# Sigmoids for the silu branches, the forget gate and the output gates moved from the vector engine to ScalarE as Exp/Ln/Exp, with the lower-bound table kept as a logarithm

A Trainium2 kernel in raw Bass, reviewed for correctness before it was run.

## The reference

~~~python
import jax
import jax.numpy as jnp
from jax import lax
import numpy as np
D_MODEL = 1024
BATCH = 1
SEQ = 1024
DEPTH = 1
DEC_BATCH = 8
DEC_SEQ = 16
PAST_LEN = 512
CHUNK = 64
SB_HEADS = 8
SB_HEAD_DIM = 64
SB_WIDTH = SB_HEADS * SB_HEAD_DIM
SB_Q_BLOCK = 128
HG_HEADS = 4
HG_KEY_DIM = 128
HG_VAL_DIM = 128
HG_KEY_WIDTH = HG_HEADS * HG_KEY_DIM
HG_VAL_WIDTH = HG_HEADS * HG_VAL_DIM
HG_BLOCK = 16
NORM_EPS = 1e-6
IN_SIZES = (SB_WIDTH, SB_WIDTH, SB_WIDTH, SB_WIDTH,
            HG_KEY_WIDTH, HG_KEY_WIDTH, HG_VAL_WIDTH, HG_VAL_WIDTH,
            D_MODEL, D_MODEL)
IN_WIDTH = sum(IN_SIZES)
kernel_name = 'stickbreak_hgrn2_streaming_step'
def rms_norm(x, g):
    xf = x.astype(jnp.float32)
    y = xf * lax.rsqrt(jnp.mean(xf * xf, axis=-1, keepdims=True) + NORM_EPS)
    return (y * g.astype(jnp.float32)).astype(x.dtype)
def stick_breaking_block(q, k, v, q_pos, k_pos):
    z = jnp.einsum('bthd,bshd->bhts', q.astype(jnp.float32), k.astype(jnp.float32)) * (SB_HEAD_DIM ** -0.5)
    mask = k_pos[None, :] < q_pos[:, None]
    log_fail = jnp.where(mask, jax.nn.log_sigmoid(-z), 0.0)
    after = lax.cumsum(log_fail, axis=3, reverse=True) - log_fail
    a = jnp.where(mask, jnp.exp(jax.nn.log_sigmoid(z) + after), 0.0)
    return jnp.einsum('bhts,bshd->bthd', a, v.astype(jnp.float32))
def stick_breaking_prompt(q, k, v):
    B, T, H, Dh = q.shape
    nq = T // SB_Q_BLOCK
    qb = q.reshape(B, nq, SB_Q_BLOCK, H, Dh).transpose(1, 0, 2, 3, 4)
    k_pos = jnp.arange(T)
    starts = jnp.arange(nq) * SB_Q_BLOCK
    def one_block(args):
        qi, s0 = args
        return stick_breaking_block(qi, k, v, s0 + jnp.arange(SB_Q_BLOCK), k_pos)
    o = lax.map(one_block, (qb, starts))
    return o.transpose(1, 0, 2, 3, 4).reshape(B, T, H, Dh)
def stick_breaking_cached(q, k, v, cache_k, cache_v):
    T = q.shape[1]
    P = cache_k.shape[1]
    k_all = jnp.concatenate([cache_k.astype(k.dtype), k], axis=1)
    v_all = jnp.concatenate([cache_v.astype(v.dtype), v], axis=1)
    return stick_breaking_block(q, k_all, v_all, P + jnp.arange(T), jnp.arange(P + T))
def hgrn2_chunkwise(q, log_f, v, s0):
    B, T, H, _ = q.shape
    pad = (-T) % HG_BLOCK
    if pad:
        widths = ((0, 0), (0, pad), (0, 0), (0, 0))
        q, log_f, v = jnp.pad(q, widths), jnp.pad(log_f, widths), jnp.pad(v, widths)
    n = (T + pad) // HG_BLOCK
    def to_blocks(a):
        return a.reshape(B, n, HG_BLOCK, H, a.shape[-1]).transpose(1, 0, 2, 3, 4)
    tril = jnp.tril(jnp.ones((HG_BLOCK, HG_BLOCK), dtype=bool))
    def step(S, blk):
        qb, lfb, vb = blk
        b = jnp.cumsum(lfb, axis=1)
        kb = -jnp.expm1(lfb)
        b_end = b[:, -1:]
        q_dec = qb * jnp.exp(b)
        k_inv = kb * jnp.exp(-b)
        att = jnp.where(tril, jnp.einsum('bthc,bshc->bhts', q_dec, k_inv), 0.0)
        o = jnp.einsum('bhts,bshv->bthv', att, vb) + jnp.einsum('bthc,bhcv->bthv', q_dec, S)
        k_end = kb * jnp.exp(b_end - b)
        S_new = jnp.exp(b_end[:, 0])[..., None] * S + jnp.einsum('bshc,bshv->bhcv', k_end, vb)
        return S_new, o
    S_fin, o = lax.scan(step, s0, (to_blocks(q), to_blocks(log_f), to_blocks(v)))
    o = o.transpose(1, 0, 2, 3, 4).reshape(B, T + pad, H, HG_VAL_DIM)[:, :T]
    return o, S_fin
def trunk_layer(x, cache_k, cache_v, s0, g_pre, w_in, b_gate, lb, hg_norm_g,
                w_branch_a, w_branch_b, w_out, g_post):
    B, T, _ = x.shape
    xn = rms_norm(x, g_pre)
    h = xn @ w_in
    points = np.cumsum(IN_SIZES)[:-1].tolist()
    sb_q, sb_k, sb_v, sb_z, hg_q, hg_f, hg_i, hg_z, gate_a, gate_b = jnp.split(h, points, axis=-1)
    b_a, b_b = jnp.split(b_gate, 2, axis=-1)
    q = sb_q.reshape(B, T, SB_HEADS, SB_HEAD_DIM)
    k = sb_k.reshape(B, T, SB_HEADS, SB_HEAD_DIM)
    v = sb_v.reshape(B, T, SB_HEADS, SB_HEAD_DIM)
    if cache_k is None:
        o_sb = stick_breaking_prompt(q, k, v)
    else:
        o_sb = stick_breaking_cached(q, k, v, cache_k, cache_v)
    f = lb + (1.0 - lb) * jax.nn.sigmoid(hg_f.astype(jnp.float32))
    log_f = jnp.log(f).reshape(B, T, HG_HEADS, HG_KEY_DIM)
    s_init = jnp.zeros((B, HG_HEADS, HG_KEY_DIM, HG_VAL_DIM), jnp.float32) if s0 is None else s0.astype(jnp.float32)
    o_hg, S_new = hgrn2_chunkwise(hg_q.astype(jnp.float32).reshape(B, T, HG_HEADS, HG_KEY_DIM), log_f,
                                  hg_i.astype(jnp.float32).reshape(B, T, HG_HEADS, HG_VAL_DIM), s_init)
    o_hg = rms_norm(o_hg, hg_norm_g)
    u_a = (o_sb.reshape(B, T, SB_WIDTH) * jax.nn.silu(sb_z)) @ w_branch_a
    u_b = (o_hg.reshape(B, T, HG_VAL_WIDTH) * jax.nn.silu(hg_z)) @ w_branch_b
    merged = jax.nn.sigmoid(gate_a + b_a) * u_a + jax.nn.sigmoid(gate_b + b_b) * u_b
    y = (x.astype(jnp.float32) + rms_norm((merged @ w_out).astype(jnp.float32), g_post)).astype(x.dtype)
    s_dtype = x.dtype if s0 is None else s0.dtype
    return y, k, v, S_new.astype(s_dtype)
def setup_inputs(seed: int = 0) -> dict:
    key = jax.random.key(seed)
    ks = jax.random.split(key, 16)
    f32 = jnp.float32
    nrm = lambda k, shape: jax.random.normal(k, shape, f32)
    return {
        'x_prompt': nrm(ks[0], (BATCH, SEQ, D_MODEL)),
        'x_sample': nrm(ks[1], (DEC_BATCH, DEC_SEQ, D_MODEL)),
        'cache_sb_k': nrm(ks[2], (DEPTH, DEC_BATCH, PAST_LEN, SB_HEADS, SB_HEAD_DIM)),
        'cache_sb_v': nrm(ks[3], (DEPTH, DEC_BATCH, PAST_LEN, SB_HEADS, SB_HEAD_DIM)),
        'state_hgrn': 0.5 * nrm(ks[4], (DEPTH, DEC_BATCH, HG_HEADS, HG_KEY_DIM, HG_VAL_DIM)),
        'g_pre': 1.0 + 0.02 * nrm(ks[5], (DEPTH, D_MODEL)),
        'w_in': nrm(ks[6], (DEPTH, D_MODEL, IN_WIDTH)) * D_MODEL ** -0.5,
        'b_gate': 0.02 * nrm(ks[7], (DEPTH, 2 * D_MODEL)),
        'hg_lb_raw': 0.1 * nrm(ks[8], (DEPTH + 1, HG_KEY_WIDTH)),
        'hg_norm_g': 1.0 + 0.02 * nrm(ks[9], (DEPTH, HG_HEADS, HG_VAL_DIM)),
        'w_branch_a': nrm(ks[10], (DEPTH, SB_WIDTH, D_MODEL)) * SB_WIDTH ** -0.5,
        'w_branch_b': nrm(ks[11], (DEPTH, HG_VAL_WIDTH, D_MODEL)) * HG_VAL_WIDTH ** -0.5,
        'w_out': nrm(ks[12], (DEPTH, D_MODEL, D_MODEL)) * D_MODEL ** -0.5,
        'g_post': 1.0 + 0.02 * nrm(ks[13], (DEPTH, D_MODEL)),
    }
def reference(x_prompt, x_sample, cache_sb_k, cache_sb_v, state_hgrn, g_pre, w_in, b_gate,
              hg_lb_raw, hg_norm_g, w_branch_a, w_branch_b, w_out, g_post):
    lb_all = jnp.cumsum(jax.nn.softmax(hg_lb_raw.astype(jnp.float32), axis=0), axis=0)
    y_p, y_s = x_prompt, x_sample
    kp_l, vp_l, sp_l, ks_l, vs_l, ss_l = [], [], [], [], [], []
    for l in range(DEPTH):
        y_p, kp, vp, sp = trunk_layer(y_p, None, None, None, g_pre[l], w_in[l], b_gate[l], lb_all[l],
                                      hg_norm_g[l], w_branch_a[l], w_branch_b[l], w_out[l], g_post[l])
        y_s, ksm, vsm, ssm = trunk_layer(y_s, cache_sb_k[l], cache_sb_v[l], state_hgrn[l], g_pre[l], w_in[l],
                                         b_gate[l], lb_all[l], hg_norm_g[l], w_branch_a[l], w_branch_b[l],
                                         w_out[l], g_post[l])
        kp_l.append(kp); vp_l.append(vp); sp_l.append(sp)
        ks_l.append(ksm); vs_l.append(vsm); ss_l.append(ssm)
    new_k_prompt = jnp.stack(kp_l)
    new_v_prompt = jnp.stack(vp_l)
    new_state_prompt = jnp.stack(sp_l)
    new_k_sample = jnp.stack(ks_l)
    new_v_sample = jnp.stack(vs_l)
    new_state_sample = jnp.stack(ss_l)
    return (y_p, y_s, new_k_prompt, new_v_prompt, new_state_prompt, new_k_sample, new_v_sample, new_state_sample)
_drawn_inputs = setup_inputs
def setup_inputs(seed=0):
    import zlib
    import numpy as np
    out = dict(_drawn_inputs(seed))
    spreads = {}
    factors = {}
    for name, (base, spread) in spreads.items():
        noise = np.random.default_rng([zlib.crc32(name.encode()), seed]).standard_normal(out[name].shape)
        drawn = base * np.exp(spread * noise) if base else spread * noise
        out[name] = jnp.asarray(drawn.astype(out[name].dtype))
    for name, factor in factors.items():
        out[name] = (out[name] * factor).astype(out[name].dtype)
    return out
~~~

## The kernel before

This version passed the check below.

Parts that the change does not touch are left out, as marked.

~~~python
from contextlib import ExitStack
import numpy as np
import concourse.bass as bass
from concourse import mybir
F32 = mybir.dt.float32
F32R = mybir.dt.float32r
ALU = mybir.AluOpType
ACT = mybir.ActivationFunctionType
P = 128
D = 1024
SEQ, STREAMS, DSEQ, PAST = 1024, 8, 16, 512
TOK = SEQ + STREAMS * DSEQ
WIN = 384
NW = TOK // WIN
KT_N = D // P
PAIRS = 4
DH = 64
QW = 512
NS = 24
PIECES = 3
EPS = 1e-6
BIG = 3.0e38
BLK = 32
NBLK = SEQ // BLK
NT = TOK // P
# ... lines 26 to 35 left out
STEPS = attention_steps()
# ... lines 37 to 45 left out
DIAGS = diagonals_until(NS - 1)
def sums_until(n):
    return sum(STEPS[i][1] > 0 for i in range(n + 1))
SUMS = sums_until(NS - 1)
# ... lines 50 to 57 left out
B_STEPS = NS + 2
B_PIECES = spread([max(QW - first_col(n), 200) if n < NS else 300 for n in range(B_STEPS)], 12 * PIECES)
A_STEPS = 3 + NT + 3
A_PIECES = spread([4, 4, 4] + [2] * (A_STEPS - 3), 12 * PIECES)
# ... lines 62 to 78 left out
X_USE_MS = (7, 10, 11)
MS_STEP = (6, 10, 11)
GROUPS = ((0, 4), (4, 8), (8, 9))
def build(nc, xT, wch, ckT, cv, st, c1, c2, yT, okT, ov, osp, oss, spill):
    with ExitStack() as ctx:
        off = [0]
        base = nc.sbuf_base + (-nc.sbuf_base) % 32
        arena = ctx.enter_context(nc.sbuf_tensor("arena", [P, (nc.sbuf_usable_end - base) // 4 - 16], F32))
# ... lines 87 to 96 left out
        def sem(name):
            return ctx.enter_context(nc.semaphore(name))
# ... lines 99 to 136 left out
        E = [take(f"E{i}", [P, QW])[0] for i in range(2)]
        SPb = [take(f"SP{i}", [P, QW])[0] for i in range(3)]
        SUM = [[take(f"SUM{h}{i}", [P, QW])[0] for i in range(2)] for h in range(2)]
# ... lines 140 to 143 left out
        EK = at("EK", [P, TOK], F32, bt_o + 13312)
        EQ = at("EQ", [P, TOK], F32, bt_o + 17920)
# ... lines 146 to 160 left out
        bank = [ctx.enter_context(nc.psum_tensor(f"bank{i}", [P, 512], F32)) for i in range(8)]
        CH, Z, OB, TB, XB = bank[0:2], bank[2:5], bank[5], bank[6], bank[7]
        UA, UB = (bank[2], bank[4]), (bank[3], bank[5])
# ... lines 164 to 375 left out
        def _(pe):
# ... lines 377 to 398 left out
            def transpose_window(n, idx, src):
# ... lines 400 to 403 left out
                i.then_inc(s_tr, 1)
            def turn_attention(pp, w12):
                c, w = divmod(w12, 3)
                if c == 2:
# ... lines 408 to 424 left out
            for p in range(PAIRS):
                recurrence_over(pe, p - 1)
                late = []
                for n in range(B_STEPS):
                    if n < NS:
                        wd, j, h = STEPS[n]
                        c0, t = first_col(n), NS * p + n
                        if n == 0:
                            pe.wait_ge(s_ev, win_of(8 * p if p else 0) + 6)
                        need(pe, s_a, t - 2)
                        nc.tensor.matmul(Z[n % 3][:, c0:QW], kT[DH * h:DH * h + DH, j * P:(j + 1) * P],
# ... lines 436 to 476 left out
                for m in range(A_STEPS):
# ... lines 478 to 515 left out
                    if m >= 3:
                        c = m - 3
                        if c < NT:
# ... lines 519 to 521 left out
                            if c >= 7:
                                pe.wait_ge(s_hl, 3 * p + 1)
                            nc.tensor.transpose(XB[:, 0:P], lf[:, c * P:(c + 1) * P], ident).then_inc(s_kt, 1)
                            pe.wait_ge(s_hqd, p + 1)
                            pe.wait_ge(s_hki, p + 1)
# ... lines 527 to 635 left out
                    y_square_sum(n - 1)
            y_square_sum(3 * KT_N - 1)
        @block.scalar
        def _(act):
            def evacuate(n, dst, waits):
                for s, v in waits:
                    need(act, s, v)
                act.wait_ge(s_win, n + 1)
                nc.scalar.activation(dst, CH[n % 2][:, 0:WIN], ACT.Copy).then_inc(s_ev, 1)
            def tmp_free(idx):
                pair, r = divmod(idx - 2, 12)
                if idx < 2:
                    return
                half, r = divmod(r, 6)
                act.wait_ge(s_silu if r >= 3 else s_tr, 6 * pair + 3 * half + r % 3 + 1)
            def exp_and_copy(n, idx, dst, waits):
                tmp_free(idx)
                act.wait_ge(s_win, n + 1)
                nc.scalar.activation(tmpT[idx % 2][:, :], CH[n % 2][:, 0:WIN], ACT.Exp, scale=-1.0).then_inc(s_ex, 1)
                evacuate(n, dst, waits)
            def window_attention(pp, w12):
                c, w = divmod(w12, 3)
                n = win_of(8 * pp if pp else 0) + w12
                cols = slice(w * WIN, (w + 1) * WIN)
                copies = (s_cp, 5 * pp)
                if c == 0:
                    for s, v in ((s_qk, NS * pp), copies):
                        need(act, s, v)
                    act.wait_ge(s_win, n + 1)
                    nc.scalar.activation(qT[:, cols], CH[n % 2][:, 0:WIN], ACT.Copy, scale=DH ** -0.5).then_inc(s_ev, 1)
                elif c == 1:
                    evacuate(n, kT[:, cols], ((s_qk, NS * pp), copies, (s_kout, 16 * pp)))
                elif c == 2:
                    tmp_free(12 * pp + w)
                    evacuate(n, tmpT[(12 * pp + w) % 2][:, :], ())
                else:
                    exp_and_copy(n, 12 * pp + 3 + w, zA[:, cols], (copies, (s_spA, 32 * pp)))
            def window_recurrence(p, w12):
                c, w = divmod(w12, 3)
                n = win_of(4 + 8 * p) + w12
                cols = slice(w * WIN, (w + 1) * WIN)
                if c == 0:
                    evacuate(n, hq[:, cols], ((s_h3, NT * p),))
                elif c == 1:
                    need(act, s_at, NT * p)
                    need(act, s_hke, 2 * p)
                    act.wait_ge(s_win, n + 1)
                    nc.scalar.activation(kb[:, cols], CH[n % 2][:, 0:WIN], ACT.Exp).then_inc(s_ev, 1)
                elif c == 2:
                    tmp_free(12 * p + 6 + w)
                    evacuate(n, tmpT[(12 * p + 6 + w) % 2][:, :], ())
                else:
                    exp_and_copy(n, 12 * p + 9 + w, zB[:, cols], ((s_spB, 16 * p),))
            def forget_log(p, w):
                act.wait_ge(s_f, 3 * p + w + 1)
                need(act, s_kt, NT * p)
                nc.scalar.activation(lf[:, w * WIN:(w + 1) * WIN], kb[:, w * WIN:(w + 1) * WIN], ACT.Ln,
                                     scale=-1.0, bias=1.0).then_inc(s_lf, 1)
            def window_gate(dm, kind, w):
                n = win_of(32 + 2 * dm + kind) + w if dm < 2 else GATE_W0 + 6 * (dm - 2) + 3 * kind + w
                dst = slots[dm] if kind == 0 else slots[gate_b_slot(dm)]
                if w == 0:
                    gate_slot_free(dm, kind)
                act.wait_ge(s_win, n + 1)
                nc.scalar.activation(dst[:, w * WIN:(w + 1) * WIN], CH[n % 2][:, 0:WIN], ACT.Exp, scale=-1.0,
                                     bias=ngate[:, 8 * kind + dm:8 * kind + dm + 1]).then_inc(s_ev, 1)
            def gate_slot_free(dm, kind):
                if dm < 2:
                    act.wait_ge(s_qk, NS * PAIRS)
                    act.wait_ge(s_av, NS * PAIRS)
                    act.wait_ge(s_cp, 5 * PAIRS)
                    act.wait_ge(s_kout, 16 * PAIRS)
                    act.wait_ge(s_vout, 16 * PAIRS)
                    act.wait_ge(s_spA, 16 * (2 * PAIRS - 1))
                elif kind == 0:
                    act.wait_ge(s_gl, 8)
                    if dm == 7:
                        act.wait_ge(s_mg, 3 * 6)
                else:
                    act.wait_ge(s_mg, 3 * (dm - 1 if dm < 7 else 7))
            act.wait_ge(s_c, 32)
            act.wait_ge(s_lb, 3)
            nc.scalar.activation(lbv[:, 1:3, :], lbv[:, 1:3, :], ACT.Exp).then_inc(s_lbe, 1)
            for w in range(NW):
                for k in range(KT_N):
                    n = KT_N * w + k
                    if k == 0:
                        act.wait_ge(s_x[w % 2], 16 * (w // 2 + 1))
                    need(act, s_xms, n - 3)
                    nc.scalar.activation(xsq[n % 4][:, :], xw[w % 2][:, k, :], ACT.Square).then_inc(s_xsq, 1)
                act.wait_ge(s_xms, KT_N * (w + 1))
                need(act, s_xn, KT_N * w)
                nc.scalar.activation(xrs[:, 0:WIN], Z[w][:, 0:WIN], ACT.Ln, scale=-1.0 / D, bias=eps_col).then_inc(s_xln, 1)
                act.wait_ge(s_xln, w + 1)
                nc.scalar.activation(xrs[:, 0:WIN], xrs[:, 0:WIN], ACT.Exp, scale=-0.5).then_inc(s_xrs, 1)
                for k in range(KT_N):
                    act.wait_ge(s_xn, KT_N * w + k + 1)
                    nc.scalar.activation(xh[:, k, w * WIN:(w + 1) * WIN], xw[w % 2][:, k, :], ACT.Copy).then_inc(s_xhi, 1)
            for w12 in range(12):
                window_attention(0, w12)
            for p in range(PAIRS):
                recurrence_over(act, p - 1)
                late = []
                for n in range(B_STEPS):
                    if n < NS:
                        c0, t = first_col(n), NS * p + n
                        act.wait_ge(s_qk, t + 1)
                        need(act, s_sp, t - 1)
                        nc.scalar.activation(E[n % 2][:, c0:QW], Z[n % 3][:, c0:QW], ACT.Exp).then_inc(s_E, 1)
                        act.wait_ge(s_E, t + 1)
                        nc.scalar.activation(E[n % 2][:, c0:QW], E[n % 2][:, c0:QW], ACT.Ln, bias=1.0).then_inc(s_L, 1)
                    if 1 <= n <= NS:
                        m = n - 1
                        c0, t = first_col(m), NS * p + m
                        act.wait_ge(s_cum, t + 1)
                        need(act, s_av, t - 1)
                        nc.scalar.activation(Aw[m % 2][:, c0:QW], Z[m % 3][:, c0:QW], ACT.Exp).then_inc(s_a, 1)
                    for c, w in late:
                        if c == 1:
                            forget_log(p, w)
                    late = []
                    for w12 in ended(B_PIECES[n]):
                        window_recurrence(p, w12)
                        late.append(divmod(w12, 3))
                attention_over(act, p)
                for m in range(A_STEPS):
                    if m == 0:
                        for r, (bk, lo, n) in enumerate(((Z[2], 4, 1), (Z[1], 2, 2), (Z[0], 0, 2))):
                            e = Es[:, lo:lo + n, :].rearrange("s j c -> s (j c)")
                            act.wait_ge(s_zs, 3 * p + r + 1)
                            nc.scalar.activation(e, bk[:, 0:256 * n], ACT.Exp).then_inc(s_Es, 1)
                            act.wait_ge(s_Es, 3 * p + r + 1)
                            nc.scalar.activation(e, e, ACT.Ln, bias=1.0).then_inc(s_Ls, 1)
                        act.wait_ge(s_ge, 2 * (p + 1))
                        nc.scalar.activation(gg[:, :], be[:, :], ACT.Exp).then_inc(s_EX, 1)
                        nc.scalar.activation(em[:, :], bm[:, NBLK:], ACT.Exp).then_inc(s_EX, 1)
                        act.wait_ge(s_A, 2 * (p + 1))
                        nc.scalar.activation(EK[:, :], lf[:, :], ACT.Exp, scale=-1.0).then_inc(s_EX, 1)
                        nc.scalar.activation(EQ[:, :], lf[:, :], ACT.Exp).then_inc(s_EX, 1)
                    if m == 1:
                        act.wait_ge(s_sps, 3 * (p + 1))
                        for r, (bk, lo, n) in enumerate(((Z[2], 4, 1), (Z[1], 2, 2), (Z[0], 0, 2))):
                            act.wait_ge(s_cs, 3 * p + r + 1)
                            nc.scalar.activation(Es[:, lo:lo + n, :].rearrange("s j c -> s (j c)"), bk[:, 0:256 * n],
                                                 ACT.Exp).then_inc(s_as, 1)
                    if m >= 3:
                        c = m - 3
# ... lines 783 to 786 left out
                        for g in range(3):
                            if c == MS_STEP[g]:
                                n = P * (GROUPS[g][1] - GROUPS[g][0])
                                act.wait_ge(s_hm, 3 * p + g + 1)
                                need(act, s_hg1, 3 * p + g)
                                nc.scalar.activation(hrs[:, 0:n], XB[:, 0:n], ACT.Ln, scale=-1.0 / P, bias=eps_col).then_inc(s_hl, 1)
                                act.wait_ge(s_hl, 3 * p + g + 1)
                                nc.scalar.activation(hrs[:, 0:n], hrs[:, 0:n], ACT.Exp, scale=-0.5).then_inc(s_hr, 1)
                        if c in (5, 9, 10):
                            g = (5, 9, 10).index(c)
# ... lines 797 to 808 left out
            for kk in range(8):
                act.wait_ge(s_gr[kk % 5], 16 * (kk // 5 + 1))
                if kk == 0:
# ... lines 812 to 815 left out
                    act.wait_ge(s_hm, 3 * PAIRS)
                nc.scalar.activation(gh[:, kk, :], slots[2 + kk % 5][:, :], ACT.Copy).then_inc(s_gh, 1)
            for dm in range(2, 8):
                for kind in range(2):
# ... lines 820 to 822 left out
            for dm in range(8):
                act.wait_ge(s_mg, 3 * dm + 3)
                nc.scalar.activation(xh[:, dm, :], slots[dm][:, :], ACT.Copy).then_inc(s_mh, 1)
            act.wait_ge(s_u, 24)
            for n in range(3 * KT_N):
                k, w = divmod(n, 3)
                act.wait_ge(s_win, OUT_W0 + n + 1)
                need(act, s_yn, n - 2)
                nc.scalar.activation(ysq[n % 3][:, :], CH[n % 2][:, 0:WIN], ACT.Square).then_inc(s_yq, 1)
                nc.scalar.activation(yb[:, k, w * WIN:(w + 1) * WIN], CH[n % 2][:, 0:WIN], ACT.Copy).then_inc(s_ev, 1)
            for w in range(NW):
                act.wait_ge(s_yn, 3 * (KT_N - 1) + w + 1)
                nc.scalar.activation(yrs[w][:, :], Z[w][:, 0:WIN], ACT.Ln, scale=-1.0 / D, bias=eps_col).then_inc(s_yl, 1)
                act.wait_ge(s_yl, w + 1)
                nc.scalar.activation(yrs[w][:, :], yrs[w][:, :], ACT.Exp, scale=-0.5).then_inc(s_yr, 1)
        @block.vector
        def _(dve):
            V = nc.vector
            def split_weights(g):
                dve.wait_ge(s_raw[g % 3], 16 * (g // 3 + 1))
                chunk_done(dve, g - 2)
                V.tensor_copy(wh[g % 2][:, :, :], wr[g % 3][:, :, :]).then_inc(s_whi, 1)
                dve.wait_ge(s_whi, g + 1)
                V.tensor_tensor(wl[g % 3][:, :, :], wr[g % 3][:, :, :], wh[g % 2][:, :, :].bitcast(F32),
                                ALU.subtract).then_inc(s_wlo, 1)
            def silu(n, idx, half):
                dve.wait_ge(s_ev, n + 1)
                V.tensor_scalar(tmpT[idx % 2][:, :], tmpT[idx % 2][:, :], 1.0, None, ALU.add).then_inc(s_sg1, 1)
                dve.wait_ge(s_sg1, half + 1)
                V.reciprocal(tmpT[idx % 2][:, :], tmpT[idx % 2][:, :]).then_inc(s_sg, 1)
            def turned(idx, dst, waits):
                for s, v in waits:
                    need(dve, s, v)
                dve.wait_ge(s_tr, idx + 1)
                V.tensor_copy(dst, TB[:, 0:WIN]).then_inc(s_te, 1)
            def window_attention(pp, w12):
                c, w = divmod(w12, 3)
                n = win_of(8 * pp if pp else 0) + w12
                if c == 3:
                    silu(n, 12 * pp + 3 + w, 6 * pp + w)
                if w == 0:
                    split_weights((8 * pp if pp else 0) + c + 1)
            def turn_attention(pp, w12):
                c, w = divmod(w12, 3)
                if c == 2:
                    turned(6 * pp + w, v_nat[:, w * WIN:(w + 1) * WIN], ((s_av, NS * pp), (s_vout, 16 * pp), (s_cp, 5 * pp)))
            def window_recurrence(p, w12):
                c, w = divmod(w12, 3)
                n = win_of(4 + 8 * p) + w12
                cols = slice(w * WIN, (w + 1) * WIN)
                if c == 1:
                    dve.wait_ge(s_ev, n + 1)
                    V.tensor_scalar(kb[:, cols], kb[:, cols], 1.0, lbv[:, 4, p:p + 1], ALU.add, ALU.mult).then_inc(s_f1, 1)
                    dve.wait_ge(s_f1, 3 * p + w + 1)
                    V.reciprocal(kb[:, cols], kb[:, cols]).then_inc(s_f, 1)
                if c == 3:
                    silu(n, 12 * p + 9 + w, 6 * p + 3 + w)
                if w == 0:
                    split_weights(4 + 8 * p + c + 1)
            def turn_recurrence(p, w12):
                c, w = divmod(w12, 3)
                if c == 2:
                    turned(6 * p + 3 + w, i_nat[:, w * WIN:(w + 1) * WIN], ((s_h3, NT * p), (s_im, NT * p)))
            def gate_window(dm, kind, w):
                n = win_of(32 + 2 * dm + kind) + w if dm < 2 else GATE_W0 + 6 * (dm - 2) + 3 * kind + w
                s = slots[dm if kind == 0 else gate_b_slot(dm)][:, w * WIN:(w + 1) * WIN]
                dve.wait_ge(s_ev, n + 1)
                V.tensor_scalar(s, s, 1.0, None, ALU.add).then_inc(s_g1, 1)
                dve.wait_ge(s_g1, 6 * dm + 3 * kind + w + 1)
                V.reciprocal(s, s).then_inc(s_sig, 1)
            dve.wait_ge(s_c, 32)
            V.memset(qbd[:, :, :, :], 0.0).then_inc(s_qz, 1)
            V.tensor_scalar(ngate[:, :], bgate, -1.0, None, ALU.mult)
            V.tensor_tensor(lbv[:, 0, :], lbraw[:, 0:4], lbraw[:, 4:8], ALU.max).then_inc(s_lb, 1)
            dve.wait_ge(s_lb, 1)
            for r in range(2):
                V.tensor_tensor(lbv[:, 1 + r, :], lbraw[:, 4 * r:4 * r + 4], lbv[:, 0, :], ALU.subtract).then_inc(s_lb, 1)
            dve.wait_ge(s_lbe, 1)
            V.tensor_tensor(lbv[:, 3, :], lbv[:, 1, :], lbv[:, 2, :], ALU.add).then_inc(s_lb, 1)
            V.reciprocal(lbv[:, 4, :], lbv[:, 2, :]).then_inc(s_lb, 1)
            dve.wait_ge(s_lb, 5)
            V.tensor_tensor(lbv[:, 4, :], lbv[:, 4, :], lbv[:, 3, :], ALU.mult).then_inc(s_lb, 1)
            dve.wait_ge(s_lb, 6)
            split_weights(0)
            for w in range(NW):
                def low(k):
                    dve.wait_ge(s_xhi, KT_N * w + k + 1)
                    cols = slice(w * WIN, (w + 1) * WIN)
                    V.tensor_tensor(xl[:, k, cols], xw[w % 2][:, k, :], xh[:, k, cols].bitcast(F32), ALU.subtract).then_inc(s_xlo, 1)
                dve.wait_ge(s_xrs, w + 1)
                for k in range(KT_N):
                    V.scalar_tensor_tensor(xw[w % 2][:, k, :], xw[w % 2][:, k, :], gpre[:, k:k + 1], xrs[:, 0:WIN],
                                           ALU.mult, ALU.mult).then_inc(s_xn, 1)
                    if k:
                        low(k - 1)
                low(KT_N - 1)
            for w12 in range(12):
                window_attention(0, w12)
# ... lines 921 to 923 left out
            for p in range(PAIRS):
                recurrence_over(dve, p - 1)
                late = []
                for n in range(B_STEPS):
                    if n < NS:
# ... lines 929 to 934 left out
                        if diagonal(n):
                            i.then_inc(s_sp1, 1)
                            dve.wait_ge(s_sp1, DIAGS * p + diagonals_until(n))
                            V.tensor_tensor(SPb[n % 3][:, c0:c0 + P], SPb[n % 3][:, c0:c0 + P], causal, ALU.mult).then_inc(s_sp, 1)
                        else:
                            i.then_inc(s_sp, 1)
                    if n >= 2:
                        wd, j, h = STEPS[n - 2]
                        if j == 0 and h == 1:
                            dve.wait_ge(s_silu, 6 * p + 3)
                            dve.wait_ge(s_av, NS * p + n - 1)
                            V.tensor_tensor(zA[:, wd * QW:(wd + 1) * QW], OB[:, :], zA[:, wd * QW:(wd + 1) * QW],
                                            ALU.mult).then_inc(s_gA, 1)
                    if n == 12:
                        dve.wait_ge(s_te, 6 * p + 3)
                        dve.wait_ge(s_silu, 6 * p + 3)
                        dve.wait_ge(s_ev, win_of(8 * p if p else 0) + 12)
                        need(dve, s_zs, 3 * p)
                        need(dve, s_os, p)
# ... lines 954 to 959 left out
                        V.tensor_copy(vs[:, :], v_nat[:, SEQ:TOK]).then_inc(s_cp, 1)
                        V.tensor_copy(zAs[:, :], zA[:, SEQ:TOK]).then_inc(s_cp, 1)
                    for w12 in late:
                        turn_recurrence(p, w12)
# ... lines 964 to 970 left out
                for m in range(A_STEPS):
                    if m == 0:
                        dve.wait_ge(s_zs, 3 * (p + 1))
                        need(dve, s_so, 16 * p)
                        V.memset(St[0][:, :], 0.0).then_inc(s_S0, 1)
                        dve.wait_ge(s_lf, 3 * (p + 1))
                        for c in range(NT):
                            cols = slice(c * P, (c + 1) * P)
                            V.tensor_tensor_scan(lf[:, cols], reset if c < 8 else reset_s, lf[:, cols], 0.0,
                                                 ALU.mult, ALU.add).then_inc(s_scan, 1)
                        dve.wait_ge(s_scan, NT * (p + 1))
                        bp = lf[:, 0:SEQ].rearrange("c (n t) -> c n t", t=BLK)
# ... lines 983 to 987 left out
                        dve.wait_ge(s_bmc, 4 * (p + 1))
                        V.tensor_tensor(bp, bp, bm[:, 0:NBLK, None].broadcast_to([P, NBLK, BLK]), ALU.subtract).then_inc(s_A, 1)
                        V.tensor_tensor(bs, bs, bm[:, NBLK:, None].broadcast_to([P, STREAMS, DSEQ]), ALU.subtract).then_inc(s_A, 1)
                        V.tensor_tensor(be[:, :], be[:, :], bm[:, :], ALU.subtract).then_inc(s_ge, 1)
                        dve.wait_ge(s_ge, 2 * p + 1)
                        V.tensor_tensor(be[:, 0:NBLK - 1], be[:, 0:NBLK - 1], bm[:, 1:NBLK], ALU.add).then_inc(s_ge, 1)
                        for r, (bk, lo, n) in enumerate(((Z[2], 4, 1), (Z[1], 2, 2), (Z[0], 0, 2))):
                            dve.wait_ge(s_Ls, 3 * p + r + 1)
# ... lines 996 to 998 left out
                            if r == 0:
                                dve.wait_ge(s_sps, 3 * p + 1)
                                V.tensor_tensor(SPs[:, 4, :], SPs[:, 4, :], smask, ALU.mult).then_inc(s_spm, 1)
                    if m == 1:
                        dve.wait_ge(s_as, 3 * p + 1)
                        V.tensor_tensor(Es[:, 4, :], Es[:, 4, :], smask, ALU.mult).then_inc(s_asm, 1)
                        dve.wait_ge(s_EX, 4 * (p + 1))
                        V.tensor_tensor(kb[:, :], kb[:, :], EK[:, :], ALU.mult).then_inc(s_hki, 1)
                        dve.wait_ge(s_hki, p + 1)
                        V.tensor_tensor(lf[:, 0:SEQ].rearrange("c (n t) -> c n t", t=BLK), kb[:, 0:SEQ].rearrange("c (n t) -> c n t", t=BLK),
                                        gg[:, 0:NBLK, None].broadcast_to([P, NBLK, BLK]), ALU.mult).then_inc(s_hke, 1)
                        V.tensor_tensor(lf[:, SEQ:TOK].rearrange("c (n t) -> c n t", t=DSEQ), kb[:, SEQ:TOK].rearrange("c (n t) -> c n t", t=DSEQ),
                                        gg[:, NBLK:, None].broadcast_to([P, STREAMS, DSEQ]), ALU.mult).then_inc(s_hke, 1)
                    if m == 2:
                        dve.wait_ge(s_os, p + 1)
                        dve.wait_ge(s_cp, 5 * (p + 1))
                        ob = OB[:, 0:256].rearrange("d (i h t) -> d i h t", h=2, t=DSEQ)
                        for h in range(2):
                            r = slice(DH * h, DH * h + DH)
                            z = zAs[r, :].rearrange("d (i t) -> d i t", t=DSEQ)
                            V.tensor_tensor(z, ob[r, :, h, :], z, ALU.mult).then_inc(s_gs, 1)
                        dve.wait_ge(s_S0l, 16 * (p + 1))
                        V.tensor_tensor(S0s[:, :, :], S0s[:, :, :], em[:, :, None].broadcast_to([P, STREAMS, P]), ALU.mult).then_inc(s_S0m, 1)
                    if m >= 3:
                        c = m - 3
                        if c < NT:
# ... lines 1025 to 1027 left out
                            V.scalar_tensor_tensor(attm[c % 2][:, :], Z[2][:, 0:P], BIG, hgmask if c < 8 else hgmask_s,
                                                   ALU.min, ALU.mult).then_inc(s_atm, 1)
                        if 1 <= c <= 8:
                            b = c - 1
# ... lines 1032 to 1034 left out
                            for s in range(4):
# ... lines 1036 to 1039 left out
                                V.scalar_tensor_tensor(St[(n + 1) % 8][:, :], St[n % 8][:, :], gg[:, n:n + 1],
                                                       Z[b % 2][:, s * P:(s + 1) * P], ALU.mult, ALU.add).then_inc(s_ch, 1)
                        if c in MS_STEP:
                            g = MS_STEP.index(c)
                            t0, t1 = GROUPS[g]
                            n = P * (t1 - t0)
                            dve.wait_ge(s_hr, 3 * p + g + 1)
                            V.tensor_tensor(oc[:, 0:n], oc[:, 0:n], hrs[:, 0:n], ALU.mult).then_inc(s_hg1, 1)
                            dve.wait_ge(s_hg1, 3 * p + g + 1)
                            dve.wait_ge(s_silu, 6 * p + 6)
                            V.scalar_tensor_tensor(zB[:, t0 * P:t1 * P], oc[:, 0:n], hgn[:, p:p + 1], zB[:, t0 * P:t1 * P],
                                                   ALU.mult, ALU.mult).then_inc(s_hg, 1)
                        if c == NT + 2:
                            dve.wait_ge(s_h3, NT * (p + 1))
                            V.tensor_tensor(S0s[:, :, :], S0s[:, :, :], gg[:, NBLK:, None].broadcast_to([P, STREAMS, P]),
                                            ALU.mult).then_inc(s_ss1, 1)
                            dve.wait_ge(s_ss1, p + 1)
                            dve.wait_ge(s_KV, NT * (p + 1))
                            for half in range(2):
                                s = S0s[:, 4 * half:4 * half + 4, :].rearrange("c i v -> c (i v)")
                                V.tensor_tensor(s, Z[half][:, :], s, ALU.add).then_inc(s_ss, 1)
                    if p + 1 < PAIRS:
                        for w12 in late:
                            turn_attention(p + 1, w12)
                        late = ended(A_PIECES[m])
                        for w12 in late:
                            window_attention(p + 1, w12)
                    else:
                        for w12 in ended(A_PIECES[m]):
                            gate_window(w12 // 6, w12 // 3 % 2, w12 % 3)
                            if w12 % 3 == 0:
                                split_weights(32 + w12 // 3 + 1)
                if p + 1 < PAIRS:
                    for w12 in late:
                        turn_attention(p + 1, w12)
            def products(dm, w):
                n = 3 * dm + w
                cols = slice(w * WIN, (w + 1) * WIN)
                dve.wait_ge(s_u, n + 1)
                dve.wait_ge(s_sig, 6 * dm + 3 + w + 1)
                a, b = slots[dm][:, cols], slots[gate_b_slot(dm)][:, cols]
                V.tensor_tensor(a, UA[n % 2][:, 0:WIN], a, ALU.mult).then_inc(s_ma, 1)
                V.tensor_tensor(b, UB[n % 2][:, 0:WIN], b, ALU.mult).then_inc(s_mb, 1)
            def merged_low(dm):
                dve.wait_ge(s_mh, dm + 1)
                V.tensor_tensor(xl[:, dm, :], slots[dm][:, :], xh[:, dm, :].bitcast(F32), ALU.subtract).then_inc(s_ml, 1)
            for kk in range(8):
                dve.wait_ge(s_gh, kk + 1)
                V.tensor_tensor(gl[:, kk, :], slots[2 + kk % 5][:, :], gh[:, kk, :].bitcast(F32), ALU.subtract).then_inc(s_gl, 1)
            for g in range(36, 56):
                dm = branch_of(g) if is_branch(g) else (g - 38) // 3 + 2
                for w in range(NW):
                    if not is_branch(g):
                        gate_window(dm, (g - 38) % 3, w)
                    else:
                        products(dm, w)
                        if dm == 7:
                            merged_low(2 * w)
                            merged_low(2 * w + 1)
                    if w == 0:
                        split_weights(g + 1)
            for dm in (6, 7):
                merged_low(dm)
            dve.wait_ge(s_u, 24)
            V.memset(no4[:, :], -1.0).then_inc(s_no, 1)
            for n in range(3 * KT_N):
                if n % 3 == 0 and n // 3 + 57 < 64:
                    dve.wait_ge(s_win, OUT_W0 + n + 1)
                    split_weights(57 + n // 3)
            for w in range(NW):
                dve.wait_ge(s_yr, w + 1)
                for k in range(KT_N):
                    s = yb[:, k, w * WIN:(w + 1) * WIN]
                    V.scalar_tensor_tensor(s, s, gpost[:, k:k + 1], yrs[w][:, :], ALU.mult, ALU.mult).then_inc(s_yg, 1)
        @block.gpsimd
        def _(pool):
            G = nc.gpsimd
            def silu_product(n, idx, half, z):
                pool.wait_ge(s_sg, half + 1)
                pool.wait_ge(s_ev, n + 1)
                G.tensor_tensor(z, z, tmpT[idx % 2][:, :], ALU.mult).then_inc(s_silu, 1)
            def window_attention(pp, w12):
                c, w = divmod(w12, 3)
                if c == 3:
# ... lines 1124 to 1130 left out
            for p in range(PAIRS):
                recurrence_over(pool, p - 1)
                for n in range(B_STEPS):
                    if n < NS and STEPS[n][1] > 0:
# ... lines 1135 to 1139 left out
                        if q == 0:
                            G.tensor_copy(dst[:, c0:QW], src[:, c0:QW]).then_inc(s_S, 1)
                        else:
                            pool.wait_ge(s_S, SUMS * p + sums_until(n - 2))
                            lo = first_col(n - 2)
                            if lo > c0:
                                G.tensor_copy(dst[:, c0:lo], src[:, c0:lo])
                            G.tensor_tensor(dst[:, lo:QW], last[:, lo:QW], src[:, lo:QW], ALU.add).then_inc(s_S, 1)
                    if 1 <= n <= NS and diagonal(n - 1):
                        m = n - 1
                        c0 = first_col(m)
                        pool.wait_ge(s_a, NS * p + m + 1)
                        G.tensor_tensor(Aw[m % 2][:, c0:c0 + P], Aw[m % 2][:, c0:c0 + P], causal, ALU.mult).then_inc(s_am, 1)
                    for w12 in ended(B_PIECES[n]):
                        window_recurrence(p, w12)
                attention_over(pool, p)
                for m in range(A_STEPS):
                    if m == 0:
                        pool.wait_ge(s_spm, p + 1)
                        for q, j in enumerate((3, 2, 1)):
# ... lines 1160 to 1162 left out
                            else:
                                pool.wait_ge(s_sps, 3 * p + (2 if j >= 2 else 3))
                                pool.wait_ge(s_Ss, 3 * p + q)
                                last = SUs[:, q - 1, :]
                            G.tensor_tensor(SUs[:, q, :], last, SPs[:, j, :], ALU.add).then_inc(s_Ss, 1)
                    if m == 1:
                        pool.wait_ge(s_EX, 4 * (p + 1))
                        G.tensor_tensor(hq[:, :], hq[:, :], EQ[:, :], ALU.mult).then_inc(s_hqd, 1)
                    if 2 <= m < NT + 2:
                        c = m - 2
# ... lines 1173 to 1179 left out
                        G.tensor_tensor(imask[:, b0:b0 + blocks, :],
                                        i_nat[:, None, c * P:(c + 1) * P].broadcast_to([P, blocks, P]),
                                        rows[:, :, None].broadcast_to([P, blocks, P]), ALU.mult).then_inc(s_im, 1)
                    if p + 1 < PAIRS:
                        for w12 in ended(A_PIECES[m]):
                            window_attention(p + 1, w12)
            for dm in range(8):
                for w in range(NW):
                    cols = slice(w * WIN, (w + 1) * WIN)
                    pool.wait_ge(s_mb, 3 * dm + w + 1)
                    pool.wait_ge(s_ma, 3 * dm + w + 1)
                    G.tensor_tensor(slots[dm][:, cols], slots[dm][:, cols], slots[gate_b_slot(dm)][:, cols], ALU.add).then_inc(s_mg, 1)
            pool.wait_ge(s_xr, 16)
            for w in range(NW):
                for k in range(KT_N):
                    cols = slice(w * WIN, (w + 1) * WIN)
                    pool.wait_ge(s_yg, KT_N * w + k + 1)
                    G.tensor_tensor(yb[:, k, cols], yb[:, k, cols], xres[:, k, cols], ALU.add).then_inc(s_yo, 1)
def constants():
    c2 = np.zeros((P, C2_W), np.float32)
# ... lines 1200 to 1215 left out
def chunk_weights(w_in, wa, wb, w_out):
    def cols(m, c):
        return m[:, c * P:(c + 1) * P].reshape(KT_N, P, P).transpose(1, 0, 2).reshape(P, KT_N * P)
    def w_in_chunk(group, p):
# ... lines 1220 to 1240 left out
def kernel(x_prompt, x_sample, cache_sb_k, cache_sb_v, state_hgrn, g_pre, w_in, b_gate, hg_lb_raw, hg_norm_g,
# ... lines 1242 to 1267 left out
    args = [nc.dram_tensor(k, v.shape, F32, kind="ExternalInput").ap() for k, v in arrays.items()]
    args += [nc.dram_tensor(k, s, F32, kind="ExternalOutput").ap() for k, s in outs.items()]
    spill = nc.dram_tensor("gated", (2 * PAIRS, P, TOK), F32, kind="Internal").ap()
# ... lines 1271 to 1281 left out
~~~

## The change

The version takes the add-and-reciprocal half of every sigmoid off VectorE and computes it on ScalarE as exp(-ln(1 + e)), in place after the exponential that ScalarE already did. The forget gate folds its factor 1 - lb into the last exponential as a per-partition bias, so `lbv[:, 4, :]` now holds ln(1 - lb). Preloading `natural_log_exp_and_others` keeps Exp and Ln in one table set. Of the window and gate work, VectorE is left with weight splitting, transposed copies and the products.

~~~diff
--- before.py
+++ after.py
@@ -647,13 +647,18 @@
                 if idx < 2:
                     return
                 half, r = divmod(r, 6)
                 act.wait_ge(s_silu if r >= 3 else s_tr, 6 * pair + 3 * half + r % 3 + 1)
-            def exp_and_copy(n, idx, dst, waits):
+            def silu(n, idx, half, dst, waits):
+                t = tmpT[idx % 2][:, :]
                 tmp_free(idx)
                 act.wait_ge(s_win, n + 1)
-                nc.scalar.activation(tmpT[idx % 2][:, :], CH[n % 2][:, 0:WIN], ACT.Exp, scale=-1.0).then_inc(s_ex, 1)
+                nc.scalar.activation(t, CH[n % 2][:, 0:WIN], ACT.Exp, scale=-1.0).then_inc(s_ex, 1)
                 evacuate(n, dst, waits)
+                act.wait_ge(s_ex, half + 1)
+                nc.scalar.activation(t, t, ACT.Ln, bias=1.0).then_inc(s_sg1, 1)
+                act.wait_ge(s_sg1, half + 1)
+                nc.scalar.activation(t, t, ACT.Exp, scale=-1.0).then_inc(s_sg, 1)
             def window_attention(pp, w12):
                 c, w = divmod(w12, 3)
                 n = win_of(8 * pp if pp else 0) + w12
                 cols = slice(w * WIN, (w + 1) * WIN)
@@ -668,9 +673,9 @@
                 elif c == 2:
                     tmp_free(12 * pp + w)
                     evacuate(n, tmpT[(12 * pp + w) % 2][:, :], ())
                 else:
-                    exp_and_copy(n, 12 * pp + 3 + w, zA[:, cols], (copies, (s_spA, 32 * pp)))
+                    silu(n, 12 * pp + 3 + w, 6 * pp + w, zA[:, cols], (copies, (s_spA, 32 * pp)))
             def window_recurrence(p, w12):
                 c, w = divmod(w12, 3)
                 n = win_of(4 + 8 * p) + w12
                 cols = slice(w * WIN, (w + 1) * WIN)
@@ -684,22 +689,31 @@
                 elif c == 2:
                     tmp_free(12 * p + 6 + w)
                     evacuate(n, tmpT[(12 * p + 6 + w) % 2][:, :], ())
                 else:
-                    exp_and_copy(n, 12 * p + 9 + w, zB[:, cols], ((s_spB, 16 * p),))
-            def forget_log(p, w):
+                    silu(n, 12 * p + 9 + w, 6 * p + 3 + w, zB[:, cols], ((s_spB, 16 * p),))
+            def forget(p, w):
+                k = kb[:, w * WIN:(w + 1) * WIN]
+                act.wait_ge(s_ev, win_of(5 + 8 * p) + w + 1)
+                nc.scalar.activation(k, k, ACT.Ln, bias=1.0).then_inc(s_f1, 1)
+                act.wait_ge(s_f1, 3 * p + w + 1)
+                nc.scalar.activation(k, k, ACT.Exp, scale=-1.0, bias=lbv[:, 4, p:p + 1]).then_inc(s_f, 1)
                 act.wait_ge(s_f, 3 * p + w + 1)
                 need(act, s_kt, NT * p)
-                nc.scalar.activation(lf[:, w * WIN:(w + 1) * WIN], kb[:, w * WIN:(w + 1) * WIN], ACT.Ln,
-                                     scale=-1.0, bias=1.0).then_inc(s_lf, 1)
+                nc.scalar.activation(lf[:, w * WIN:(w + 1) * WIN], k, ACT.Ln, scale=-1.0, bias=1.0).then_inc(s_lf, 1)
             def window_gate(dm, kind, w):
                 n = win_of(32 + 2 * dm + kind) + w if dm < 2 else GATE_W0 + 6 * (dm - 2) + 3 * kind + w
                 dst = slots[dm] if kind == 0 else slots[gate_b_slot(dm)]
                 if w == 0:
                     gate_slot_free(dm, kind)
                 act.wait_ge(s_win, n + 1)
                 nc.scalar.activation(dst[:, w * WIN:(w + 1) * WIN], CH[n % 2][:, 0:WIN], ACT.Exp, scale=-1.0,
                                      bias=ngate[:, 8 * kind + dm:8 * kind + dm + 1]).then_inc(s_ev, 1)
+                s = dst[:, w * WIN:(w + 1) * WIN]
+                act.wait_ge(s_ev, n + 1)
+                nc.scalar.activation(s, s, ACT.Ln, bias=1.0).then_inc(s_g1, 1)
+                act.wait_ge(s_g1, 6 * dm + 3 * kind + w + 1)
+                nc.scalar.activation(s, s, ACT.Exp, scale=-1.0).then_inc(s_sig, 1)
             def gate_slot_free(dm, kind):
                 if dm < 2:
                     act.wait_ge(s_qk, NS * PAIRS)
                     act.wait_ge(s_av, NS * PAIRS)
@@ -712,11 +726,15 @@
                     if dm == 7:
                         act.wait_ge(s_mg, 3 * 6)
                 else:
                     act.wait_ge(s_mg, 3 * (dm - 1 if dm < 7 else 7))
+            nc.scalar.preload_act_table_set("natural_log_exp_and_others")
             act.wait_ge(s_c, 32)
             act.wait_ge(s_lb, 3)
             nc.scalar.activation(lbv[:, 1:3, :], lbv[:, 1:3, :], ACT.Exp).then_inc(s_lbe, 1)
+            act.wait_ge(s_lb, 6)
+            nc.scalar.activation(lbv[:, 4, :], lbv[:, 4, :], ACT.Ln).then_inc(s_lbe, 1)
+            act.wait_ge(s_lbe, 2)
             for w in range(NW):
                 for k in range(KT_N):
                     n = KT_N * w + k
                     if k == 0:
@@ -751,9 +769,9 @@
                         need(act, s_av, t - 1)
                         nc.scalar.activation(Aw[m % 2][:, c0:QW], Z[m % 3][:, c0:QW], ACT.Exp).then_inc(s_a, 1)
                     for c, w in late:
                         if c == 1:
-                            forget_log(p, w)
+                            forget(p, w)
                     late = []
                     for w12 in ended(B_PIECES[n]):
                         window_recurrence(p, w12)
                         late.append(divmod(w12, 3))
@@ -844,53 +862,29 @@
                 V.tensor_copy(wh[g % 2][:, :, :], wr[g % 3][:, :, :]).then_inc(s_whi, 1)
                 dve.wait_ge(s_whi, g + 1)
                 V.tensor_tensor(wl[g % 3][:, :, :], wr[g % 3][:, :, :], wh[g % 2][:, :, :].bitcast(F32),
                                 ALU.subtract).then_inc(s_wlo, 1)
-            def silu(n, idx, half):
-                dve.wait_ge(s_ev, n + 1)
-                V.tensor_scalar(tmpT[idx % 2][:, :], tmpT[idx % 2][:, :], 1.0, None, ALU.add).then_inc(s_sg1, 1)
-                dve.wait_ge(s_sg1, half + 1)
-                V.reciprocal(tmpT[idx % 2][:, :], tmpT[idx % 2][:, :]).then_inc(s_sg, 1)
             def turned(idx, dst, waits):
                 for s, v in waits:
                     need(dve, s, v)
                 dve.wait_ge(s_tr, idx + 1)
                 V.tensor_copy(dst, TB[:, 0:WIN]).then_inc(s_te, 1)
             def window_attention(pp, w12):
                 c, w = divmod(w12, 3)
-                n = win_of(8 * pp if pp else 0) + w12
-                if c == 3:
-                    silu(n, 12 * pp + 3 + w, 6 * pp + w)
                 if w == 0:
                     split_weights((8 * pp if pp else 0) + c + 1)
             def turn_attention(pp, w12):
                 c, w = divmod(w12, 3)
                 if c == 2:
                     turned(6 * pp + w, v_nat[:, w * WIN:(w + 1) * WIN], ((s_av, NS * pp), (s_vout, 16 * pp), (s_cp, 5 * pp)))
             def window_recurrence(p, w12):
                 c, w = divmod(w12, 3)
-                n = win_of(4 + 8 * p) + w12
-                cols = slice(w * WIN, (w + 1) * WIN)
-                if c == 1:
-                    dve.wait_ge(s_ev, n + 1)
-                    V.tensor_scalar(kb[:, cols], kb[:, cols], 1.0, lbv[:, 4, p:p + 1], ALU.add, ALU.mult).then_inc(s_f1, 1)
-                    dve.wait_ge(s_f1, 3 * p + w + 1)
-                    V.reciprocal(kb[:, cols], kb[:, cols]).then_inc(s_f, 1)
-                if c == 3:
-                    silu(n, 12 * p + 9 + w, 6 * p + 3 + w)
                 if w == 0:
                     split_weights(4 + 8 * p + c + 1)
             def turn_recurrence(p, w12):
                 c, w = divmod(w12, 3)
                 if c == 2:
                     turned(6 * p + 3 + w, i_nat[:, w * WIN:(w + 1) * WIN], ((s_h3, NT * p), (s_im, NT * p)))
-            def gate_window(dm, kind, w):
-                n = win_of(32 + 2 * dm + kind) + w if dm < 2 else GATE_W0 + 6 * (dm - 2) + 3 * kind + w
-                s = slots[dm if kind == 0 else gate_b_slot(dm)][:, w * WIN:(w + 1) * WIN]
-                dve.wait_ge(s_ev, n + 1)
-                V.tensor_scalar(s, s, 1.0, None, ALU.add).then_inc(s_g1, 1)
-                dve.wait_ge(s_g1, 6 * dm + 3 * kind + w + 1)
-                V.reciprocal(s, s).then_inc(s_sig, 1)
             dve.wait_ge(s_c, 32)
             V.memset(qbd[:, :, :, :], 0.0).then_inc(s_qz, 1)
             V.tensor_scalar(ngate[:, :], bgate, -1.0, None, ALU.mult)
             V.tensor_tensor(lbv[:, 0, :], lbraw[:, 0:4], lbraw[:, 4:8], ALU.max).then_inc(s_lb, 1)
@@ -898,12 +892,12 @@
             for r in range(2):
                 V.tensor_tensor(lbv[:, 1 + r, :], lbraw[:, 4 * r:4 * r + 4], lbv[:, 0, :], ALU.subtract).then_inc(s_lb, 1)
             dve.wait_ge(s_lbe, 1)
             V.tensor_tensor(lbv[:, 3, :], lbv[:, 1, :], lbv[:, 2, :], ALU.add).then_inc(s_lb, 1)
-            V.reciprocal(lbv[:, 4, :], lbv[:, 2, :]).then_inc(s_lb, 1)
+            dve.wait_ge(s_lb, 4)
+            V.reciprocal(lbv[:, 3, :], lbv[:, 3, :]).then_inc(s_lb, 1)
             dve.wait_ge(s_lb, 5)
-            V.tensor_tensor(lbv[:, 4, :], lbv[:, 4, :], lbv[:, 3, :], ALU.mult).then_inc(s_lb, 1)
-            dve.wait_ge(s_lb, 6)
+            V.tensor_tensor(lbv[:, 4, :], lbv[:, 2, :], lbv[:, 3, :], ALU.mult).then_inc(s_lb, 1)
             split_weights(0)
             for w in range(NW):
                 def low(k):
                     dve.wait_ge(s_xhi, KT_N * w + k + 1)
@@ -1065,9 +1059,8 @@
                         for w12 in late:
                             window_attention(p + 1, w12)
                     else:
                         for w12 in ended(A_PIECES[m]):
-                            gate_window(w12 // 6, w12 // 3 % 2, w12 % 3)
                             if w12 % 3 == 0:
                                 split_weights(32 + w12 // 3 + 1)
                 if p + 1 < PAIRS:
                     for w12 in late:
@@ -1088,11 +1081,9 @@
                 V.tensor_tensor(gl[:, kk, :], slots[2 + kk % 5][:, :], gh[:, kk, :].bitcast(F32), ALU.subtract).then_inc(s_gl, 1)
             for g in range(36, 56):
                 dm = branch_of(g) if is_branch(g) else (g - 38) // 3 + 2
                 for w in range(NW):
-                    if not is_branch(g):
-                        gate_window(dm, (g - 38) % 3, w)
-                    else:
+                    if is_branch(g):
                         products(dm, w)
                         if dm == 7:
                             merged_low(2 * w)
                             merged_low(2 * w + 1)
~~~

## The check

The check is the build for the chip, then a run in the instruction-level simulator with its race detector on. The run must end, and the outputs must be finite and agree with the reference within bounds. The ways it can end:

A. it passes
B. a data race: two accesses to the same memory (SBUF, PSUM or DRAM) that nothing orders, a PSUM bank conflict among them
C. a semaphore race: a wait that different increments can meet, or an increment or clear that is not ordered with a wait and can change what the wait sees
D. deadlock or hang: instructions wait on each other for ever, whether the build finds the cycle, the simulator stops, or the run times out
E. NaN or inf turns up in an output or on the way
F. wrong values: finite, but they differ from the reference by more than the check allows
G. a read of memory that was never written or still holds another tile's data, or an access out of bounds
H. the build refuses the kernel: no space, an operand or instruction that the hardware rules do not allow, or a check of the builder such as low-precision accumulation
I. the chip stops the program with an error

## The review, before the run

**In-place chains on ScalarE.** Each chain waits on its own previous increment.
- Silu: Exp increments `s_ex`, then `act.wait_ge(s_ex, half + 1)`, Ln, `act.wait_ge(s_sg1, half + 1)`, Exp to `s_sg`. `half` is 6pp+w, then 6p+3+w. ScalarE meets these windows in the order 0..2, 3..5, 6..8, up to 23, so each count equals half+1.
- Forget: `s_f1` and `s_f` run 3p+w+1 in window order. `win_of(5 + 8 * p) + w + 1` must equal `win_of(4 + 8 * p) + 3 + w + 1`. Each chunk has three windows, and the same step is used across chunks 32 to 35, so it does. `forget` runs one step after its window ended, so that increment is already issued.
- Gates: `s_g1` and `s_sig` run 6dm+3kind+w+1, which is the order of the calls.

**tmpT.** ScalarE writes it and GpSimd reads it after `pool.wait_ge(s_sg, half + 1)`. Reuse goes through the unchanged `tmp_free`, which waits on `s_silu` or `s_tr` for idx-2. VectorE no longer touches it.

**CH banks.** Both reads of CH (Exp, then the Copy in `evacuate`) come before the new Ln, and `s_ev` still follows the Copy. In gates only the first Exp reads CH.

**lbv.** The `s_lb` counts are max 1, subtractions 3, sum 4, reciprocal 5, product 6. VectorE waits 4 before the in-place reciprocal and 5 before the product. ScalarE waits 6 before Ln, then `s_lbe` 2. VectorE needs only `s_lbe` 1, issued before ScalarE's wait for 6, so there is no cycle. The dropped VectorE wait for 6 guards nothing, since VectorE does not read `lbv` again.

**Orderings lost with the old VectorE waits.** This is where a hidden race could sit.
- kb is now last written by ScalarE before `V.tensor_tensor(kb[:, :], kb[:, :], EK[:, :], ALU.mult)`. VectorE has waited `s_lf` 3(p+1) and `s_EX` 4(p+1), both raised after ScalarE waited on `s_f`.
- ScalarE no longer waits for VectorE through `s_f`. Overwriting kb and lf is still covered by `need(act, s_hke, 2 * p)`, `need(act, s_at, NT * p)` and `need(act, s_kt, NT * p)`. gg and em are covered by `s_ge`, Es by `s_zs`, hrs by `s_hg1`.
- GpSimd loses its VectorE ordering through `s_sg`. Its read of i_nat follows `s_EX`, which follows `s_A`, which VectorE raises after the turned copies. SUM follows `s_sp`.
- VectorE's copies of qT, kT and zA at n == 12 keep explicit `s_ev`, `s_te` and `s_silu` waits.
- `products` waits `s_sig` for the second gate. The first gate's count is smaller and comes from the same engine, so slot reads are ordered.

**Weights and deadlock.** VectorE can run further ahead, but `split_weights` still waits `s_raw` and `chunk_done(dve, g - 2)`. The new ScalarE waits are met by its own earlier instructions, apart from `s_lb` 6. Silu products now need one engine fewer.

**Numerics.** exp(-ln(1+e^hf) + ln(1-lb)) equals (1-lb)/(1+e^hf), the old kb. 1-lb is e2/(e1+e2), in (0, 1), so Ln is finite. Inputs are of order one, so no exponential overflows. The Trainium skill, page "ScalarE: Activation LUTs", gives exp errors of some hundred ULP, about 2e-5 relative, and the attention already depends on such results.

**Shapes and rules.** `lbv[:, 4, p:p+1]` is a [128, 1] fp32 bias, the same form as `ngate`. Immediate `bias=1.0` with Ln was already in use.

**Least trusted place.** `nc.scalar.preload_act_table_set("natural_log_exp_and_others")` is a new call. The same skill page names that set as holding exp and ln, and says the compiler back end puts a load before any activation that needs another set. Next come the omitted helpers `recurrence_over` and `attention_over`, whose waits cannot be read here.

Chances: A 83, B 6, C 2, D 2, E 1, F 2, G 1, H 3, I 0.

Forecast: A

## The result

The version passed the check.

## Why

The pass fits the lines. As far as the printed lines show, every VectorE wait that went away guarded work that ScalarE now does itself, or has another wait on the same path.

**Lower-bound table.** The old reciprocal read `lbv[:, 2, :]`, so it did not depend on the sum issued just before it. The new one reads and overwrites `lbv[:, 3, :]`, which is that sum, and the change adds `dve.wait_ge(s_lb, 4)`. The product then waits for 5 and ScalarE's Ln for 6. Keeping the old wait structure would have left the reciprocal and the sum unordered on `lbv[:, 3, :]` (not run).

`s_lbe` now rises twice. VectorE's wait for 1 can be met only by the first increment, because the second comes after ScalarE's wait for `s_lb` 6, which VectorE reaches later. That also rules out a cycle.

**Three-step chains in place.** Ln reads what Exp wrote on the same engine, and the last Exp reads what Ln wrote.
- In `silu` the waits are `s_ex` and `s_sg1`, both at `half + 1`. `half` takes 0 to 2 for the first attention windows, 3 to 5 for the first recurrence windows, and so on to 23, so each `half + 1` equals the number of increments issued.
- In `forget` the first wait is `win_of(5 + 8 * p) + w + 1`. With three windows per chunk it is the count after window w of the forget chunk.
- In `window_gate` the counts are 6dm + 3kind + w + 1.

In `silu` or `window_gate`, a base one too low would let a step read before its producer finished. One too high would make ScalarE wait for an increment only it can issue, and hang (neither run).

**kb.** VectorE multiplies kb by EK after waiting for `s_lf` at 3(p+1) and `s_EX` at 4(p+1). ScalarE raises both after its `s_f` wait. In the next pair, ScalarE's first Exp into kb is held by `need(act, s_at, NT * p)` and `need(act, s_hke, 2 * p)`, and its write to lf by `need(act, s_kt, NT * p)`. None of these relied on VectorE's old part in `s_f`.

**tmpT and gate slots.** GpSimd still reads tmpT after `pool.wait_ge(s_sg, half + 1)`, and `tmp_free` still guards reuse. `products` waits for `s_sig` at 6dm + 3 + w + 1. That increment follows the first gate's three on the same engine, so both operands are covered. Each semaphore taken over has one incrementing engine in the printed lines.

**Numbers.** 1 - lb is e2/(e1 + e2), the product now stored before Ln. exp(-ln(1 + e) + ln(1 - lb)) is (1 - lb)/(1 + e), the value the old code formed with a reciprocal. Storing the old inverse and taking its Ln would have flipped the sign of the bias and given wrong gates (not run).

The evidence does not settle how much error margin is left, whether the omitted waits carry orderings named here only in part, or whether the preload call affects anything beyond table loading. No run of this version without it is shown.

## On a chip

The simulator pass leaves open the accuracy of the longer Exp/Ln/Exp chains for other inputs. The Trainium skill, page "ScalarE: Activation LUTs", says those functions are piecewise cubics, gives exp errors of up to 165 ULP measured over [1, 2) and 187 ULP computed from the tables over [-10, 10], and says a function missing from the active set gives a wrong result without a fault. No chip run is shown.

## The review in hindsight

The forecast was right. The deciding step was the section "Orderings lost with the old VectorE waits": it took buffers that had been ordered through VectorE's part in `s_f`, `s_sg` or `s_sig` and named, for each one listed, a wait that still orders it, with kb closed by `s_lf` and `s_EX`. The `lbv` counts were worked out to 6 and the absence of a cycle was argued from code order.

Two steps were thinner than the rest. The numerics paragraph bounds the error with exp alone, while the result of exp(-ln(1 + e)) also carries Ln's absolute error as a relative one, and no figure for Ln is given. The `lbv` paragraph lists the wait for 4 without saying that the old code had no need of it, although that new dependency is easy to miss in the rewrite. Neither changes the outcome. The doubt about the preload call was fair, as it had no earlier use in the printed code.

## What to carry to other kernels

When work moves from one engine to another, list every wait the old engine loses and find, for each buffer it ordered, the remaining wait that still does so. Then check the chain on the new engine: each in-place step should wait for the running count of the previous step's increments, this one's included. When an instruction's operand changes, as from `lbv[:, 2, :]` to `lbv[:, 3, :]`, ask which new producer it depends on. If a semaphore gains a second increment, show that earlier waits on it cannot be met by the new one.
